# A change to a kernel

A Trainium2 kernel in raw Bass. Each change is traced through the code before it is run; then its result is given, and at the end why.

## The inputs

From the reference program:

~~~python
D_MODEL = 1024
BATCH = 1
SEQ = 256
DEPTH = 1
HEAD_DIM = 64
RMS_EPS = 1e-6
NEG_INF = -1e30
ATTN_SCALE = HEAD_DIM ** -0.5
POOL_WIDTH = 512
POOL_GROUPS = 4
POOL_GROUP_DIM = POOL_WIDTH // POOL_GROUPS
POOL_WINDOWS = (2, 4, 8, 16)
SWA_Q_HEADS = 8
SWA_KV_HEADS = 2
SWA_GROUP = SWA_Q_HEADS // SWA_KV_HEADS
SWA_WINDOW = 128
SWA_BLOCK = 128
SWA_WIDTH = SWA_Q_HEADS * HEAD_DIM
SWA_KV_WIDTH = SWA_KV_HEADS * HEAD_DIM
MOBA_HEADS = 8
MOBA_BLOCK = 256
MOBA_TOPK = 3
MOBA_Q_CHUNK = 64
MOBA_WIDTH = MOBA_HEADS * HEAD_DIM
N_BRANCH = 3
IN_SIZES = (POOL_WIDTH, POOL_WIDTH,
            SWA_WIDTH, SWA_KV_WIDTH, SWA_KV_WIDTH, SWA_WIDTH,
            MOBA_WIDTH, MOBA_WIDTH, MOBA_WIDTH, MOBA_WIDTH,
            N_BRANCH * D_MODEL)
IN_WIDTH = sum(IN_SIZES)
N_FOX_HEADS = 8
N_SB_HEADS = 8
FOX_WIDTH = N_FOX_HEADS * HEAD_DIM
SB_WIDTH = N_SB_HEADS * HEAD_DIM
N_GROUPS = 4
EXPERTS_PER_GROUP = 4
N_EXPERTS = N_GROUPS * EXPERTS_PER_GROUP
TOP_K_EXPERTS = 2
N_MOD = 6
def setup_inputs(seed=0):
    out = dict(first_inputs(seed))
    for name, value in second_inputs(seed + 1).items():
        if name != "x":
            out[name + "_2"] = value
    return out
def setup_inputs(seed=0):
    import zlib
    import numpy as np
    out = dict(_drawn_inputs(seed))
    spreads = {}
    factors = {'sink_logits': 8.0,
     'ada_b_2': 3.33,
     'norm1_g_2': 8.0,
     'b_forget_2': 8.0,
     'norm2_g_2': 5.529,
     'router_group_b_2': 8.0,
     'router_expert_b_2': 8.0,
     'final_g_2': 2.802}
    for name, (base, spread) in spreads.items():
        noise = np.random.default_rng([zlib.crc32(name.encode()), seed]).standard_normal(out[name].shape)
        drawn = base * np.exp(spread * noise) if base else spread * noise
        out[name] = jnp.asarray(drawn.astype(out[name].dtype))
    for name, factor in factors.items():
        out[name] = (out[name] * factor).astype(out[name].dtype)
    return out
~~~

## The kernel

This version passes the check below. Parts that the changes do not touch are left out, as marked.

~~~python
from contextlib import ExitStack
import numpy as np
import concourse.bass as bass
from concourse import mybir
F32 = mybir.dt.float32
F32R = mybir.dt.float32r
I32 = mybir.dt.int32
ALU = mybir.AluOpType
ACT = mybir.ActivationFunctionType
X = mybir.AxisListType.X
LN_EXP, SILU_SET = "natural_log_exp_and_others", "silu_and_others"
P = 128
T = 256
TT = T // P
D = 1024
KD = D // P
HD = 64
W512 = 512
# ... lines 19 to 25 left out
SLOTS = 64
# ... lines 27 to 31 left out
SPLIT = 4
POOL_FROM = 1
FIRST = ("cv",)
PIECES = (1, 0, 2, 3)
ADA_EARLY = 8
IN1 = dict(ax=0, az=512, bq=1024, bkv=1536, bz=1792, cq=2304, ck=2816, cv=3328, cz=3840, gate=4352)
IN2 = dict(qa=0, ka=512, va=1024, fa=1536, qb=1544, kb=2056, vb=2568, gate=3080)
VEC = {}
# ... lines 40 to 42 left out
    VEC[_name] = slice(_at, _at + _n)
    _at += _n
N_VEC = _at
CON = {}
# ... lines 47 to 69 left out
def plan():
    steps = []
    unit = lambda *u: steps.append(("unit",) + u)
    def unit_and_heads(u, n):
        if n == 2:
            steps.append(("begin",) + u)
            heads(todo)
        unit(*u)
# ... lines 78 to 87 stand in the diff
        if ada_due:
            unit("mod", ada_due.pop(0))
        if ada and not mod_only:
# ... lines 91 to 106 left out
    for name in ("cz", "bz", "az", "ax", "cq", "ck"):
        unit("fm", name, 0)
        unit("fm", name, 1)
        if name in ("ax", "ck"):
            some_ada()
# ... lines 112 to 119 stand in the diff
    for n, (u, entering) in enumerate(seq):
        unit_and_heads(u, entering)
# ... lines 122 to 131 stand in the diff
            some_ada()
    assert not todo
    steps += [("sigmoid", 16), ("y_split", "b"), ("fa_split",), ("y_split_low", "b")]
# ... lines 135 to 173 left out
            some_ada()
    some_ada(mod_only=True)
    unit("fa",)
# ... lines 177 to 184 stand in the diff
           (("proj", "f", 0, 1), 1), (("proj", "f", 1, 0), 0), (("proj", "f", 1, 1), 0)]
    for u, n in seq:
        unit_and_heads(u, n)
# ... lines 188 to 218 left out
    split = []
    for s in steps:
        split += [c for c in chunk_of(s) if c[0] != "ada" and c not in split]
    places, before = [], {}
# ... lines 223 to 231 left out
    for m, (place, first_use) in enumerate(places):
        if split[m] == FIRST:
            continue
        for i, q in enumerate(PIECES):
            at = min([place + i * (first_use - place) // (2 * SPLIT)] + [p for p, _ in places[m + 1:m + 2]])
# ... lines 237 to 240 left out
    steps = [x for i, s in enumerate(steps) for x in before.get(i, []) + [s]]
# ... lines 242 to 277 left out
def last_reader(chunk, first=False):
# ... lines 279 to 288 left out
    return slots, loads, uses, sorted((at, s) for s, at in enumerate(free))
SLOTS_OF_CHUNKS, LOADS_OF_SLOT, DENSE_LOADS, SLOTS_LEFT = place_chunks()
# ... lines 291 to 302 left out
def two_block_kernel(nc, a, out):
# ... lines 304 to 308 left out
    with ExitStack() as ctx:
        def sb(name, shape, dt=F32):
            return ctx.enter_context(nc.sbuf_tensor(name, shape, dt))
        def sem(name):
            return ctx.enter_context(nc.semaphore(name))
        rounded = {}
        def two_names(name, shape):
            at = -(-nc.sbuf_base // 32) * 32
            t = sb(name, shape)
# ... lines 318 to 332 stand in the diff
        probT = attn[:, 2:4, :]
        stat = sb("stat", [P, 10, 9])
        hstat = sb("hstat", [P, 2, 12])
        mod = sb("mod", [P, 2 * N_MOD, 4])
        aff = sb("aff", [P, 2, KD])
        c_wide = sb("c_wide", [P, KD, 32])
# ... lines 339 to 345 stand in the diff
        xn = gate_tm[:, 0]
# ... lines 347 to 352 stand in the diff
        fm4 = lambda at: work[:, at:at + 1024].rearrange("p (n t) -> p n t", n=4)
        y_high = dict(c=fm4(0), b=fm4(1024), a=fm4(2048), f=fm4(0), s=fm4(1024))
        y_low = {br: mixed[:, i] for br, i in dict(c=0, b=1, a=2, f=0, s=1).items()}
# ... lines 356 to 359 left out
        qm, km, vm, qs = fm4(0), fm4(1024), tm2(2048), fm4(3072)
        kb2, vb2 = gates[:, 16:20, :], gates[:, 20:24, :].rearrange("p k t -> p (k t)").rearrange("p (t n) -> p t n", t=TT)
        kvs = work[:, 4096:4608]
        soft = mixed[:, 2, 0:3, :].rearrange("p k t -> p (k t)").rearrange("p (b n) -> p b n", b=2)
# ... lines 364 to 374 left out
        psum = ctx.enter_context(nc.psum_tensor("psum", [P, 8, W512], F32))
        bank = [psum[:, i, :] for i in range(8)]
        unit_bank, o_bank, score_bank, trans_bank = bank[0:3], bank[3], bank[4:6], bank[6:8]
        out_bank = bank[0:4]
        gu_bank, x_bank = bank[4:6], bank[6:8]
        cs = lambda name: con[:, CON[name]]
        ident, ones = cs("ident"), cs("ones")
        x_loaded = [sem(f"x_loaded{t}") for t in range(TT)]
        ident_loaded = sem("ident_loaded")
        con_loaded = sem("con_loaded")
# ... lines 385 to 416 left out
        scores_done = sem("scores_done")
        scores_masked = sem("scores_masked")
        max_ready = sem("max_ready")
        exp_done = sem("exp_done")
        probs_ready = sem("probs_ready")
        pt_done = sem("pt_done")
        stick_ready = sem("stick_ready")
        pt_evicted = sem("pt_evicted")
        o_done = sem("o_done")
        o_evicted = sem("o_evicted")
# ... lines 427 to 432 stand in the diff
        sel_ready = sem("sel_ready")
        rounds_ready = sem("rounds_ready")
        dve_chain = sem("dve_chain")
# ... lines 436 to 460 left out
        def evicted(u):
            return (act_evicted if evictor(u) == "act" else dve_evicted), evict_count(u)
# ... lines 463 to 505 left out
        def _(sp):
# ... lines 507 to 516 left out
            first = slot(FIRST).rearrange("p (k n) -> p k n", n=W512)
            for q in pieces(FIRST):
                rows = slice(q * KD // SPLIT, (q + 1) * KD // SPLIT)
                sp.dma_start(first[:, rows, :], chunk_source(FIRST)[:, rows, :]).then_inc(first_loaded[q], 16)
            for n, c in enumerate(CHUNKS):
# ... lines 522 to 525 left out
                at, last_use = SLOTS_OF_CHUNKS[n]
# ... lines 527 to 604 left out
        def _(pe):
# ... lines 606 to 621 left out
            def unit(n, u, halves):
# ... lines 623 to 690 left out
                elif kind == "proj":
                    _, br, t, half = u
# ... lines 693 to 698 left out
                elif kind == "mT":
                    _, blk, t, half = u
                    pe.wait_ge(*evicted(("proj", "a" if blk == 1 else "s", t, half)))
# ... lines 702 to 704 left out
                elif kind == "wout":
                    _, blk, t, half = u
                    w = parts(("wout", blk, half), W512)
                    pe.wait_ge(*evicted(("mT", blk, t, 1)))
# ... lines 709 to 712 left out
                elif kind == "FT":
                    pe.wait_ge(fox_ready, 1)
# ... lines 715 to 717 left out
                elif kind == "logit":
                    t = u[1]
                    for k in range(KD):
                        if k % 4 == 0:
                            pe.wait_ge(*evicted(("hT", 2, t, k // 4)))
# ... lines 723 to 735 left out
            def operands(h):
                if h < 8:
# ... lines 738 to 800 stand in the diff
                                        skip_group_check=True)
            rank_bank = (len(UNITS) - 1) % 3
            EARLY_RESIDUALS = [i for i in range(4) if i != rank_bank][-2:]
            n, begun = 0, False
            for s in STEPS:
                if s == ("unit", "rank"):
                    pe.wait_ge(o_evicted, 16)
                    pe.wait_ge(act_evicted, evict_count([u for u in UNITS if evictor(u) == "act"][-1]))
                    pe.wait_ge(*evicted(("logit", 1)))
# ... lines 810 to 911 left out
        def _(act_e):
            links = [0]
            def link(ins):
                links[0] += 1
                ins.then_inc(act_chain, 1)
                act_e.wait_ge(act_chain, links[0])
# ... lines 918 to 1005 left out
            def probs(h):
                s = score[:, h % 2, :]
                if h < 24:
                    st = hstat[:, h % 2, :]
                    act_e.wait_ge(max_ready, h + 1)
                    if 8 <= h < 16:
                        nc.scalar.activation(st[:, 4:6], st[:, 0:2], ACT.Exp, bias=vec[:, VEC["sink"]][:, h - 8:h - 7])
                    nc.scalar.activation(s[:, 0:P], s[:, 0:P], ACT.Exp, bias=st[:, 0:1], accum_out=st[:, 2:3])
                    nc.scalar.activation(s[:, P:384], s[:, P:384], ACT.Exp, bias=st[:, 1:2], accum_out=st[:, 3:4])\
                      .then_inc(exp_done, 1)
                else:
                    z = soft[:, h % 2, :]
                    act_e.wait_ge(scores_masked, h + 1)
                    if h >= 26:
                        act_e.wait_ge(pt_done, h - 1)
                    else:
                        act_e.wait_ge(unit_done, UNITS.index(("proj", "a", 1, 1)) + 1)
                    link(nc.scalar.activation(z, s, ACT.Abs))
                    link(nc.scalar.activation(z, z, ACT.Exp, scale=-1.0))
                    nc.scalar.activation(z, z, ACT.Ln, bias=1.0).then_inc(exp_done, 1)
# ... lines 1026 to 1032 stand in the diff
                else:
                    act_e.wait_ge(stick_ready, h - 23)
                    nc.scalar.activation(probT[:, h % 2, :], score[:, h % 2, :], ACT.Exp).then_inc(pt_evicted, 1)
            def sigmoid(first_tile):
                block = 2 if first_tile < 16 and gates_made[0] >= 3 else 1
                units = [u for u in UNITS if u[0] == "tm" and u[1] in [f"{'gh'[block - 1]}{first_tile // 4 + i}" for i in range(2)]]
# ... lines 1039 to 1045 left out
            def split(c, q):
# ... lines 1047 to 1054 left out
                nc.scalar.activation(as_rounded(high(c)[:, piece]), src[:, piece], ACT.Copy).then_inc(chunk_hi, 1)
            def y_split(br):
                if br == "a":
                    act_e.wait_ge(*evicted(("mix", 1)))
                act_e.wait_ge(o_evicted, dict(a=4, c=4, b=8, f=12, s=16)[br])
                nc.scalar.activation(as_rounded(y_high[br]), y_low[br], ACT.Copy).then_inc(y_hi, 1)
            def load_final_g(i):
                if i == 0:
# ... lines 1063 to 1069 stand in the diff
                act_e.wait_ge(small_loaded, 16 * 3)
                nc.scalar.activation(as_rounded(fa_hi[:, :, :]), fa_w[:, :, :], ACT.Copy).then_inc(fa_hi_ready, 1)
            def logf():
# ... lines 1073 to 1075 left out
                nc.scalar.activation(fox[:, 1, :], fox[:, 2, :], ACT.Ln, bias=1.0).then_inc(fox_log, 1)
            n = 0
            for s in STEPS:
                if s[0] == "unit":
                    unit(n, s[1:])
                    n += 1
                elif s[0] == "norm":
# ... lines 1083 to 1092 stand in the diff
                    act_e.wait_ge(group_shifted, 1)
                    nc.scalar.activation(rt[:, 100:140], rt[:, 100:140], ACT.Exp).then_inc(group_exp, 1)
            def xg_half(it):
# ... lines 1096 to 1105 left out
            with act_e.Fori(0, rounds) as r:
                with act_e.Fori(0, PAIRS) as pair:
                    it = r * PAIRS + pair
                    for e in range(2):
                        act_e.wait_ge(gu_done, it * 2 + e + 1)
                        nc.scalar.activation(sil[HD:P, e, :], gu_bank[e][0:HD, :], ACT.Silu).then_inc(silu_done, 1)
# ... lines 1112 to 1116 left out
                    for half in range(2):
# ... lines 1118 to 1123 left out
                        nc.scalar.activation(as_rounded(y_high_pair[:, cols]), y_pair[:, cols], ACT.Copy).then_inc(y_high_ready, 1)
# ... lines 1125 to 1127 left out
        def _(pool_e):
            for s in STEPS:
                if s[0] == "split" and not low_on_dve(*s[1:]):
                    _, c, q = s
# ... lines 1132 to 1136 left out
        def _(dve):
            v = nc.vector
            links = [0]
            def link(ins):
                links[0] += 1
                ins.then_inc(dve_chain, 1)
                dve.wait_ge(dve_chain, links[0])
            dve.wait_ge(c_exp, 1)
            link(v.tensor_scalar(c_tmp[:, 1, :], c_tmp[:, 0, :], 1.0, None, ALU.add))
            link(v.reciprocal(c_tmp[:, 0, :], c_tmp[:, 1, :]))
# ... lines 1147 to 1153 stand in the diff
                dve.wait_ge(half_sumsq_ready, HALF_NORMS.index((n, t)) + 1)
                v.tensor_scalar(s[:, 8:9], s[:, 6:7], 1.0 / D, EPS, ALU.mult, ALU.add).then_inc(half_mean_ready, 1)
            def norm(n, t):
# ... lines 1157 to 1163 left out
                v.tensor_scalar(s[:, 1:2], s[:, 0:1], 1.0 / D, eps, ALU.mult, ALU.add).then_inc(ms_ready, 1)
# ... lines 1165 to 1178 left out
                else:
# ... lines 1180 to 1186 left out
                    v.tensor_scalar(xn[:, t, :], x_res[:, t, :], rstd, None, ALU.mult).then_inc(xn_ready, 1)
            def unit(n, u):
# ... lines 1189 to 1202 left out
                if kind == "hT" and u[1] == 0:
                    _, _, t, half = u
                    rows, cols = slice(4 * half, 4 * half + 4), slice(t * P, (t + 1) * P)
                    last = v.tensor_tensor(as_rounded(hT_lo[:, rows, cols]), b.rearrange("p (k t) -> p k t", k=4),
                                           was_rounded(hT[:, rows, cols]), ALU.subtract)
                elif kind == "hT":
                    _, norm_i, t, half = u
# ... lines 1210 to 1220 left out
                    if norm_i == 1:
                        link(last)
                        rows = slice(4 * half, 4 * half + 4), slice(t * P, (t + 1) * P)
                        last = v.tensor_tensor(as_rounded(hT_lo[:, rows[0], rows[1]]), hT_lo[:, rows[0], rows[1]],
                                               was_rounded(hT[:, rows[0], rows[1]]), ALU.subtract)
                elif kind == "mT":
                    _, blk, t, half = u
# ... lines 1228 to 1242 left out
                elif kind == "mod":
                    c = u[1]
                    if c // 2 in (2, 5):
                        dve.wait_ge(gate_rows_loaded, 16)
                        row = gate_rows[:, c // 2 == 5, (c % 2) * W512:(c % 2 + 1) * W512]
# ... lines 1248 to 1251 left out
                elif kind == "proj":
                    _, br, t, half = u
                    place = dict(c=2, b=1, a=0, f=0, s=1)
                    at = lambda br: gate_tm[:, place[br], t, half * W512:(half + 1) * W512]
# ... lines 1256 to 1261 left out
                elif kind == "wout":
                    _, blk, t, half = u
# ... lines 1264 to 1266 left out
                    else:
                        dve.wait_ge(dve_evicted, evict_count(u) - 1)
                        link(v.tensor_tensor(tmp, b[:, :], gate_rows[:, 0, half * W512:(half + 1) * W512], ALU.mult))
                        last = v.tensor_tensor(x, x, tmp, ALU.add)
                elif kind == "logit":
# ... lines 1272 to 1278 stand in the diff
                    pos = rt[:, 300:336].rearrange("p (t e) -> p t e", t=TT)
                    sel = rt[:, 0:32].rearrange("p (t e) -> p t e", t=TT)
                    link(v.scalar_tensor_tensor(pos[:, :, 0:16], b[:, 0:32].rearrange("p (t e) -> p t e", t=TT), 1.0,
# ... lines 1282 to 1286 left out
            def pool():
                dve.wait_ge(*evicted(("fm", "ax", 1)))
# ... lines 1289 to 1302 left out
            def split_low(c, q):
# ... lines 1304 to 1307 left out
            def y_split_low(br):
                dve.wait_ge(y_hi, Y_SPLITS.index(br) + 1)
                v.tensor_tensor(as_rounded(y_low[br]), y_low[br], was_rounded(y_high[br]), ALU.subtract).then_inc(y_split_done, 1)
            def fa_split():
                dve.wait_ge(fa_hi_ready, 1)
                v.tensor_tensor(as_rounded(fa_w[:, :, :]), fa_w[:, :, :], was_rounded(fa_hi[:, :, :]), ALU.subtract).then_inc(fa_split_done, 1)
            def mods(i):
                c = (2, 8)[i]
                dve.wait_ge(*evicted(("mod", c + 1)))
# ... lines 1317 to 1329 stand in the diff
                    else:
                        dve.wait_ge(pt_evicted, h - 1)
                mask = cs("mask_causal" if h < 8 or 16 <= h < 24 else "mask_swa" if h < 16 else "mask_strict")
                if 16 <= h < 24:
                    v.scalar_tensor_tensor(s[:, 0:P], b[:, 0:P], foxT[:, 0, h - 16:h - 15], mask[:, 0:P], ALU.add, ALU.add)
                    v.scalar_tensor_tensor(s[:, P:384], b[:, P:384], foxT[:, 1, h - 16:h - 15], mask[:, P:384], ALU.add, ALU.add)\
# ... lines 1336 to 1374 stand in the diff
            def logf():
                dve.wait_ge(fox_log, 1)
# ... lines 1377 to 1382 stand in the diff
                more = rt[:, scratch:scratch + 16 * n].rearrange("p (n i j) -> p n i j", n=n, i=4)
                same = rt[:, scratch + 16 * n:scratch + 32 * n].rearrange("p (n i j) -> p n i j", n=n, i=4)
                tie = cs("tie").rearrange("p (i j) -> p i j", i=4).unsqueeze(1).to_broadcast([P, n, 4, 4])
                v.tensor_tensor(more, other, own, ALU.is_gt)
                link(v.tensor_tensor(same, other, own, ALU.is_equal))
                link(v.tensor_tensor(same, same, tie, ALU.mult))
# ... lines 1389 to 1395 stand in the diff
            def route():
                dve.wait_ge(*evicted(("logit", 1)))
                fours = TT + TT * 4
# ... lines 1399 to 1413 left out
                v.tensor_tensor(sel, two, top.unsqueeze(2).to_broadcast([P, 8, 4]), ALU.mult).then_inc(sel_ready, 1)
# ... lines 1415 to 1430 left out
            def slots():
                dve.wait_ge(*evicted(("rank",)))
# ... lines 1433 to 1438 left out
                v.tensor_scalar(n_rounds[:, :], r[:, 3:4], 1.0, None, ALU.add).then_inc(rounds_ready, 1)
# ... lines 1440 to 1442 left out
            def columns(ap, pair):
                return ap[:, :, bass.ds(pair * 2, 2)].unsqueeze(3).to_broadcast([P, TT, 2, SLOTS])
            n = 0
            for s in STEPS:
# ... lines 1447 to 1454 stand in the diff
                for k in range(4, KD):
                    last = v.tensor_scalar(xg[:, k, :], x_bank[1][:, (k - 4) * P:(k - 3) * P], aff[:, 1, k:k + 1],
                                           mod[:, 7, k - 4:k - 3], ALU.mult, ALU.add)
# ... lines 1458 to 1460 left out
            def combined(it, pair, first=False):
# ... lines 1462 to 1464 left out
                v.tensor_tensor(combine, onehot, columns(comb, pair), ALU.mult).then_inc(combine_ready, 1)
            def slots_turned(it, odd):
                dve.wait_ge(combT_done, it + 1)
                turned = x_bank[0][:, 0:T]
                for e in range(2):
                    v.tensor_reduce(weight[HD:P, e:e + 1], turned[e * SLOTS:(e + 1) * SLOTS, :], X, ALU.add)
                v.tensor_scalar(as_rounded(slotT[odd]), turned, 0.0, None, ALU.not_equal).then_inc(slotT_ready, 1)
# ... lines 1472 to 1477 left out
            v.tensor_copy(as_rounded(y_high_pair), y_pair).then_inc(y_high_ready, 2)
            dve.wait_ge(y_high_ready, 2)
            v.tensor_tensor(as_rounded(y_pair), y_pair, was_rounded(y_high_pair), ALU.subtract).then_inc(y_ready, 2)
            def expert_pair(it, pair, odd):
                dve.wait_ge(gather_done, it * 2 + 2)
                dve.wait_ge(combine_ready, it + 1)
                v.tensor_tensor(onehot, iota, columns(pos, pair + 1), ALU.is_equal).then_inc(onehot_ready, 1)
                combined(it + 1, pair + 1)
                for e in range(2):
                    dve.wait_ge(silu_done, it * 2 + e + 1)
                    v.scalar_tensor_tensor(act[e * SLOTS:(e + 1) * SLOTS, :], sil[HD:P, e, :], weight[HD:P, e:e + 1],
                                           gu_bank[e][HD:P, :], ALU.mult, ALU.mult).then_inc(act_ready, 1)
# ... lines 1490 to 1492 left out
                for e in range(2):
                    dve.wait_ge(down_done, it * 2 + e + 1)
                    rows = slice(e * SLOTS, (e + 1) * SLOTS)
# ... lines 1496 to 1505 left out
            with dve.Fori(0, rounds) as r:
# ... lines 1507 to 1510 left out
                v.tensor_scalar(pos, pos, -float(SLOTS), None, ALU.add).then_inc(pos_moved, 1)
                dve.wait_ge(pos_moved, r + 1)
            for t in range(TT):
                norm(4, t)
def by_partition(w):
    return np.ascontiguousarray(w.reshape(-1, P, w.shape[1]).transpose(1, 0, 2).reshape(P, -1))
# ... lines 1517 to 1530 stand in the diff
    else:
        w, at = ((inp["w_in"], IN1["gate"]) if c[0][0] == "g" else (inp["w_in_2"], IN2["gate"]))
        at += W512 * int(c[0][1])
    return w[0][:, at:at + W512]
def kernel(**inputs):
    import concourse.bacc as bacc
    from concourse.bass_utils import run_bass_kernel_spmd
    inp = {k: np.asarray(v) for k, v in inputs.items()}
    columns = lambda v: v.reshape(-1, P).T
    rows = lambda v: np.broadcast_to(v.reshape(1, -1), (P, v.size))
    forget = np.zeros((P, 1), np.float32)
    forget[0:8, 0] = inp["b_forget_2"][0]
# ... lines 1543 to 1549 stand in the diff
    arrays["chunks"] = np.stack([by_partition(chunk_weights(inp, c)) for c in WIDE_CHUNKS])
    arrays["w_bkv"] = by_partition(chunk_weights(inp, ("bkv",)))
    for n in ("expert_w_gate_2", "expert_w_up_2", "expert_w_down_2"):
# ... lines 1553 to 1567 left out
~~~

## The check

Each version is built for the chip and then run in the instruction-level simulator with its race detector on. The run must end, and the outputs must be finite and agree with the reference within bounds. A version can fail by a data race, a semaphore race, a deadlock, NaN or inf, wrong values, a read of memory that it has not written, or a refusal by the build. The simulator fills memory that was never written with NaN and refuses most reads of bytes that still belong to an earlier tile.

## Change 1, to the kernel above

~~~diff
--- before.py
+++ after.py
@@ -78,10 +78,14 @@
         heads(todo, min(n, 1))
     def heads(todo, n=1):
         for _ in range(n):
-            h = todo.pop(0)
-            for kind, g in (("S", h), ("T", h - 1), ("V", h - 2)):
-                if first <= g < last:
-                    steps.append((kind, g))
+            steps.extend(todo.pop(0))
+    def pairs_of_heads(first):
+        turns = [[("S", first), ("P", first)], []]
+        for p in range(first, first + 8):
+            more = p + 1 < first + 8
+            turns.append([("S", p + 1)] * more + [("T", p)] + [("P", p + 1)] * more)
+            turns.append([("V", p)])
+        return turns
     ada = list(range(2 * N_MOD))
     ada_due = []
     def some_ada(mod_only=False):
@@ -112,8 +116,7 @@
         if name == "ax":
             steps.append(("pool",))
     steps.append(("load_final_g", 0))
-    first, last = 0, 16
-    todo = list(range(0, 18))
+    todo = pairs_of_heads(0)
     seq = [(("fm", "bq", 0), 1), (("fm", "bq", 1), 1), (("bkv",), 1), (("mix", 0), 0), (("mix", 1), 0)]
     seq += [(("tm", f"g{i}", t), 2 if (i, t) in ((2, 0), (3, 0), (0, 0)) else 1) for i in (4, 5, 2, 3, 0, 1) for t in range(TT)]
     low_due = None
@@ -122,10 +125,10 @@
         if low_due:
             steps.append(("y_split_low", low_due))
             low_due = None
-        if n == 10:
+        if n == 11:
             steps.append(("y_split", "c"))
             low_due = "c"
-        if n == 11:
+        if n == 12:
             steps.append(("y_split", "a"))
             low_due = "a"
         if u in (("bkv",), ("tm", "g5", 1), ("tm", "g3", 1)):
@@ -177,8 +180,7 @@
     steps.append(("logf",))
     unit("fm", "qb", 0)
     unit("FT",)
-    first, last = 16, 32
-    todo = list(range(16, 34))
+    todo = pairs_of_heads(8)
     seq = [(("fm", "qb", 1), 1), (("fm", "kb", 0), 1), (("fm", "kb", 1), 2), (("tm", "h0", 0), 1),
            (("tm", "h0", 1), 2), (("tm", "h1", 0), 1), (("tm", "h1", 1), 2), (("tm", "h2", 0), 1),
            (("tm", "h2", 1), 2), (("tm", "h3", 0), 1), (("tm", "h3", 1), 2), (("proj", "f", 0, 0), 1),
@@ -318,15 +320,15 @@
             rounded[name] = nc.alloc_sbuf_tensor_at(name + "_rounded", shape, F32R, offset=at)
             return t
         shared = dict(hT=[P, KD, T], work=[P, 6656], mixed=[P, 3, 4, T],
-                      gates=[P, 24, T], fa_w=[P, KD, 8], fa_hi=[P, KD, 8], x_res=[P, TT, D])
+                      gates=[P, 24, T], fa_w=[P, KD, 8], fa_hi=[P, KD, 8], x_res=[P, TT, D],
+                      sig=[P, 2, W512], fox_pick=[104, 8])
         ring = [two_names(f"ring{i}", [P, CHUNK]) for i in range(RING + 2)]
-        hT, work, mixed, gates, fa_w, fa_hi, x_res = (two_names(n, shape) for n, shape in shared.items())
+        hT, work, mixed, gates, fa_w, fa_hi, x_res, sig, fox_pick = (two_names(n, shape) for n, shape in shared.items())
         as_rounded = lambda ap: bass.AP(rounded[ap.tensor.name], ap.offset, ap.ap)
         was_rounded = lambda ap: as_rounded(ap).bitcast(F32)
         con = sb("con", [P, N_CON])
         vec = sb("vec", [P, N_VEC])
         gate_rows = sb("gate_rows", [P, 2, D])
-        sig = sb("sig", [P, 2, W512])
         ada_acc = sb("ada_acc", [P, W512])
         attn = sb("attn", [P, 4, 384])
         score = attn[:, 0:2, :]
@@ -339,7 +341,6 @@
         c_tmp = sb("c_tmp", [P, 2, KD])
         pw = sb("pw", [P, 4, P])
         rt_w = sb("rt_w", [P, KD, 20])
-        fox_neg_ident = sb("fox_neg_ident", [8, 8])
         foxT = sb("foxT", [P, TT, 8])
         n_rounds = sb("n_rounds", [P, 1], I32)
         gate_tm = gates[:, :, :].rearrange("p k t -> p (k t)").rearrange("p (b t f) -> p b t f", b=3, t=TT)
@@ -347,6 +348,7 @@
         fin_g = sig[:, :, :].rearrange("p h n -> p (h n)")
         norm_rows = fin_g
         fox = sig[0:8, :, :].rearrange("p h n -> p (h n)").rearrange("p (r t) -> p r t", r=4)
+        fox_split = sig[0:104, :, :].rearrange("p h n -> p (h n)")[:, 0:384]
         tmp = attn[:, :, :].rearrange("p b n -> p (b n)")[:, D:D + W512]
         junk = attn[:, :, :].rearrange("p b n -> p (b n)")[:, 0:D]
         hT_lo = work[:, 4608:6656].rearrange("p (k t) -> p k t", k=KD)
@@ -427,6 +429,7 @@
         fox_abs = sem("fox_abs")
         fox_log = sem("fox_log")
         fox_ready = sem("fox_ready")
+        fox_split_done = sem("fox_split_done")
         mods_ready = sem("mods_ready")
         group_shifted = sem("group_shifted")
         group_exp = sem("group_exp")
@@ -738,63 +741,72 @@
                     lo = HD * (h % 2)
                     return qm[lo:lo + HD, h // 2], km[lo:lo + HD, h // 2], [vm[:, t, h * HD:(h + 1) * HD] for t in range(TT)]
                 if h < 16:
-                    g = (h - 8) // 4
-                    lo = HD * g
-                    return (qs[lo:lo + HD, (h - 8) % 4], kvs[lo:lo + HD, 0:T],
-                            [kvs[:, T + t * P + g * HD:T + t * P + (g + 1) * HD] for t in range(TT)])
+                    lo = HD * (h % 2)
+                    return (qs[lo:lo + HD, (h - 8) // 2], kvs[lo:lo + HD, 0:T],
+                            [kvs[:, T + t * P + lo:T + t * P + lo + HD] for t in range(TT)])
                 i = h % 8
                 lo = HD * (i % 2)
                 q, k, v = (qm, km, vm) if h < 24 else (qs, kb2, vb2)
                 return q[lo:lo + HD, i // 2], k[lo:lo + HD, i // 2], [v[:, t, i * HD:(i + 1) * HD] for t in range(TT)]
-            def wait_operands(h):
-                if h in (0, 8, 16, 24):
+            def wait_operands(p):
+                if p % 4 == 0:
                     for u in ((("fm", "cq", 1), ("fm", "ck", 1)), (("fm", "bq", 1), ("bkv",)),
-                              (("fm", "qa", 1), ("fm", "ka", 1), ("FT",)), (("fm", "qb", 1), ("fm", "kb", 1)))[h // 8]:
+                              (("fm", "qa", 1), ("fm", "ka", 1), ("FT",)), (("fm", "qb", 1), ("fm", "kb", 1)))[p // 4]:
                         pe.wait_ge(*evicted(u))
-            def scores(h):
-                wait_operands(h)
-                if h >= 2:
-                    pe.wait_ge(scores_masked, h - 1)
-                b = score_bank[h % 2]
-                q, k, _ = operands(h)
-                if h < 24:
-                    fox_head = 16 <= h
+                if p == 8:
+                    pe.wait_ge(fox_split_done, 1)
+            def scores(p):
+                wait_operands(p)
+                if p:
+                    pe.wait_ge(scores_masked, 2 * p)
+                pair = [(score_bank[h % 2],) + operands(h)[0:2] for h in (2 * p, 2 * p + 1)]
+                if p < 12:
+                    fox_pair = 8 <= p
+                    if fox_pair:
+                        for h in (2 * p, 2 * p + 1):
+                            rows = slice(HD * (h % 2), HD * (h % 2) + 40)
+                            nc.tensor.matmul(score_bank[h % 2][:, 0:384],
+                                             as_rounded(fox_pick[rows, h - 16:h - 15]).to_broadcast([40, P]),
+                                             as_rounded(fox_split[rows]), start=True, stop=False, skip_group_check=True)
                     for t, (lo, n) in enumerate(((0, P), (P, T))):
-                        last = nc.tensor.matmul(b[:, lo:lo + n], q[:, t * P:(t + 1) * P], k[:, 0:n],
-                                                start=True, stop=not fox_head)
-                        if fox_head:
-                            row = fox_neg_ident[:, h - 16:h - 15].to_broadcast([8, P])
-                            last = nc.tensor.matmul(b[:, lo:lo + n], row, fox[:, 2, 0:n], start=False, stop=True)
+                        for b, q, k in pair:
+                            last = nc.tensor.matmul(b[:, lo:lo + n], q[:, t * P:(t + 1) * P], k[:, 0:n],
+                                                    start=not fox_pair, stop=True, skip_group_check=True)
                 else:
-                    nc.tensor.matmul(b[:, 0:T], k[:, 0:P], q[:, 0:T], start=True, stop=True)
-                    last = nc.tensor.matmul(b[:, T:T + P], k[:, P:T], q[:, P:T], start=True, stop=True)
+                    for b, q, k in pair:
+                        nc.tensor.matmul(b[:, 0:T], k[:, 0:P], q[:, 0:T], start=True, stop=True)
+                    for b, q, k in pair:
+                        last = nc.tensor.matmul(b[:, T:T + P], k[:, P:T], q[:, P:T], start=True, stop=True)
                 last.then_inc(scores_done, 1)
-            def turn(h):
-                b = trans_bank[h % 2]
-                if h >= 2:
-                    pe.wait_ge(pt_evicted, h - 1)
-                pe.wait_ge(probs_ready, h + 1)
-                if h < 24:
-                    for j in range(3):
-                        last = nc.tensor.transpose(b[:, j * P:(j + 1) * P], score[:, h % 2, j * P:(j + 1) * P], ident)
-                else:
-                    nc.tensor.matmul(b[:, 0:384], cs("suffix"), soft[:, h % 2, :], start=True, stop=False,
+            def turn(p):
+                for h in (2 * p, 2 * p + 1):
+                    b = trans_bank[h % 2]
+                    if p:
+                        pe.wait_ge(pt_evicted, h - 1)
+                    pe.wait_ge(probs_ready, h + 1)
+                    if p < 12:
+                        for j in range(3):
+                            last = nc.tensor.transpose(b[:, j * P:(j + 1) * P], score[:, h % 2, j * P:(j + 1) * P], ident)
+                    else:
+                        nc.tensor.matmul(b[:, 0:384], cs("suffix"), soft[:, h % 2, :], start=True, stop=False,
+                                         skip_group_check=True)
+                        last = nc.tensor.matmul(b[:, P:T], ones[:, 0:P], soft[:, h % 2, T:T + P], start=False, stop=True,
+                                                skip_group_check=True)
+                    last.then_inc(pt_done, 1)
+            def values(p):
+                if p % 4 == 0:
+                    pe.wait_ge(*evicted((("tm", "cv", 1), ("bkv",), ("tm", "va", 1), ("tm", "vb", 1))[p // 4]))
+                if p:
+                    pe.wait_ge(o_evicted, p)
+                pe.wait_ge(pt_evicted, 2 * p + 2)
+                pair = [(h % 2, o_bank[HD * (h % 2):HD * (h % 2) + HD, :], operands(h)[2]) for h in (2 * p, 2 * p + 1)]
+                for at, o, v in pair:
+                    nc.tensor.matmul(o[:, 0:T], v[0], probT[:, at, 0:T], start=True, stop=False,
                                      skip_group_check=True)
-                    last = nc.tensor.matmul(b[:, P:T], ones[:, 0:P], soft[:, h % 2, T:T + P], start=False, stop=True,
+                for at, o, v in pair:
+                    last = nc.tensor.matmul(o[:, P:T], v[1], probT[:, at, T:T + P], start=False, stop=True,
                                             skip_group_check=True)
-                last.then_inc(pt_done, 1)
-            def values(h):
-                if h in (0, 8, 16, 24):
-                    pe.wait_ge(*evicted((("tm", "cv", 1), ("bkv",), ("tm", "va", 1), ("tm", "vb", 1))[h // 8]))
-                if h % 2 == 0 and h >= 2:
-                    pe.wait_ge(o_evicted, h // 2)
-                pe.wait_ge(pt_evicted, h + 1)
-                _, _, v = operands(h)
-                o = o_bank[HD * (h % 2):HD * (h % 2) + HD, :]
-                nc.tensor.matmul(o[:, 0:T], v[0], probT[:, h % 2, 0:T], start=True, stop=False,
-                                 skip_group_check=True)
-                nc.tensor.matmul(o[:, P:T], v[1], probT[:, h % 2, T:T + P], start=False, stop=True,
-                                 skip_group_check=True).then_inc(o_done, 1)
+                last.then_inc(o_done, 1)
             def residual(n):
                 t, half = n // 2, n % 2
                 return nc.tensor.matmul(out_bank[n], ident, x_res[:, t, half * W512:(half + 1) * W512], start=True, stop=True,
@@ -1026,7 +1038,7 @@
             def turned(h):
                 act_e.wait_ge(pt_done, h + 1)
                 if h >= 2:
-                    act_e.wait_ge(o_done, h - 1)
+                    act_e.wait_ge(o_done, h // 2)
                 if h < 24:
                     nc.scalar.activation(probT[:, h % 2, :], trans_bank[h % 2][:, 0:384], ACT.Copy)\
                       .then_inc(pt_evicted, 1)
@@ -1063,7 +1075,7 @@
                     act_e.wait_ge(*evicted(SILU_UNITS[-1]))
                     act_e.dma_start(fin_g, a["fin1"]).then_inc(fin1_loaded, 16)
                 else:
-                    act_e.wait_ge(scores_done, 24)
+                    act_e.wait_ge(scores_done, 12)
                     act_e.wait_ge(scores_masked, 24)
                     act_e.dma_start(fin_g, a["fin2"]).then_inc(fin2_loaded, 16)
             def fa_split():
@@ -1083,10 +1095,12 @@
                     norm(s[1], s[2])
                 elif s[0] in ("norm_half", "sigmoid", "split", "y_split", "fa_split", "load_final_g"):
                     dict(norm_half=norm_half, load_final_g=load_final_g, sigmoid=sigmoid, split=split, y_split=y_split, fa_split=fa_split)[s[0]](*s[1:])
-                elif s[0] == "S":
-                    probs(s[1])
+                elif s[0] == "P":
+                    probs(2 * s[1])
+                    probs(2 * s[1] + 1)
                 elif s[0] == "T":
-                    turned(s[1])
+                    turned(2 * s[1])
+                    turned(2 * s[1] + 1)
                 elif s[0] == "logf":
                     logf()
                 elif s[0] == "route":
@@ -1147,7 +1161,9 @@
             link(v.memset(c_wide[:, :, :], 0.0))
             v.tensor_tensor(c_wide[:, :, 0], c_tmp[:, 0, :], vec[:, VEC["c"]], ALU.mult).then_inc(c_ready, 1)
             dve.wait_ge(ident_loaded, 16)
-            v.tensor_scalar(fox_neg_ident[:, :], ident[0:8, 0:8], -1.0, None, ALU.mult)
+            picked = hstat[0:104, 0, 0:8]
+            link(v.tensor_reduce(picked, ident[0:104, :].rearrange("p (b j) -> p j b", b=4)[:, 0:8, :], X, ALU.add))
+            v.tensor_scalar(as_rounded(fox_pick[:, :]), picked, -1.0, None, ALU.mult)
             norms_on_xn = [0]
             def norm_half(n, t):
                 s = stat[:, NORMS.index((n, t)), :]
@@ -1272,7 +1288,7 @@
                     t = u[1]
                     rb = vec[:, VEC["router_b"]]
                     if t == 0:
-                        dve.wait_ge(o_done, 32)
+                        dve.wait_ge(o_done, 16)
                     v.tensor_tensor(rt[:, 32 + 4 * t:36 + 4 * t], b[:, 0:4], rb[:, 0:4], ALU.add)
                     last = v.tensor_tensor(rt[:, 40 + 16 * t:56 + 16 * t], b[:, 4:20], rb[:, 4:20], ALU.add)
                 elif kind == "rank":
@@ -1317,13 +1333,9 @@
                 g = vec[:, VEC["norm1_g" if i == 0 else "norm2_g"]]
                 v.scalar_tensor_tensor(aff[:, i, :], mod[:, c:c + 2, :].rearrange("p c j -> p (c j)"), 1.0, g,
                                        ALU.add, ALU.mult).then_inc(mods_ready, 1)
-            def probs(h):
+            def masked(h):
                 s = score[:, h % 2, :]
-                st = hstat[:, h % 2, :]
                 b = score_bank[h % 2]
-                dve.wait_ge(scores_done, h + 1)
-                if h == 0:
-                    dve.wait_ge(con_loaded, 16)
                 if h >= 2:
                     if h - 2 < 24:
                         dve.wait_ge(pt_done, h - 1)
@@ -1336,39 +1348,49 @@
                      .then_inc(scores_masked, 1)
                 else:
                     v.tensor_tensor(s, b[:, 0:384], mask, ALU.add).then_inc(scores_masked, 1)
-                dve.wait_ge(scores_masked, h + 1)
-                if h < 24:
-                    ins = v.tensor_reduce(st[:, 0:1], s[:, 0:P], X, ALU.max, negate=True)
-                    ins = v.tensor_reduce(st[:, 1:2], s[:, P:384], X, ALU.max, negate=True)
-                    if 8 <= h < 16:
-                        link(ins)
-                        link(v.tensor_scalar(st[:, 8:9], vec[:, VEC["sink"]][:, h - 8:h - 7], -1.0, None, ALU.mult))
-                        ins = v.tensor_scalar(st[:, 0:2], st[:, 0:2], st[:, 8:9], None, ALU.min)
-                    ins.then_inc(max_ready, 1)
+            def probs(p):
+                dve.wait_ge(scores_done, p + 1)
+                if p == 0:
+                    dve.wait_ge(con_loaded, 16)
+                pair = (2 * p, 2 * p + 1)
+                for h in pair:
+                    masked(h)
+                for h in pair:
+                    s, st = score[:, h % 2, :], hstat[:, h % 2, :]
+                    dve.wait_ge(scores_masked, h + 1)
+                    if h < 24:
+                        ins = v.tensor_reduce(st[:, 0:1], s[:, 0:P], X, ALU.max, negate=True)
+                        ins = v.tensor_reduce(st[:, 1:2], s[:, P:384], X, ALU.max, negate=True)
+                        if 8 <= h < 16:
+                            link(ins)
+                            link(v.tensor_scalar(st[:, 8:9], vec[:, VEC["sink"]][:, h - 8:h - 7], -1.0, None, ALU.mult))
+                            ins = v.tensor_scalar(st[:, 0:2], st[:, 0:2], st[:, 8:9], None, ALU.min)
+                        ins.then_inc(max_ready, 1)
+                for h in pair:
+                    s, st = score[:, h % 2, :], hstat[:, h % 2, :]
                     dve.wait_ge(exp_done, h + 1)
-                    if 8 <= h < 16:
-                        link(v.tensor_tensor(st[:, 2:4], st[:, 2:4], st[:, 4:6], ALU.add))
-                    link(v.reciprocal(st[:, 6:8], st[:, 2:4]))
-                    v.tensor_scalar(s[:, 0:P], s[:, 0:P], st[:, 6:7], None, ALU.mult)
-                    v.tensor_scalar(s[:, P:384], s[:, P:384], st[:, 7:8], None, ALU.mult).then_inc(probs_ready, 1)
-                else:
-                    dve.wait_ge(exp_done, h + 1)
-                    z = soft[:, h % 2, :]
-                    v.scalar_tensor_tensor(z, s, 0.0, z, ALU.max, ALU.add).then_inc(probs_ready, 1)
-            def turned(h):
-                if h >= 24:
-                    dve.wait_ge(pt_done, h + 1)
-                    s = score[:, h % 2, :]
-                    v.tensor_tensor(s, s, trans_bank[h % 2][:, 0:384], ALU.subtract).then_inc(stick_ready, 1)
-            def outputs(h):
-                if h % 2 == 0:
-                    return
-                dve.wait_ge(o_done, h + 1)
-                mixer = (0, 1, 0, 1)[h // 8]
-                y = mixed[:, mixer, (h % 8) // 2, :]
-                if h < 16:
-                    if h in (1, 9):
-                        dve.wait_ge(*evicted(("fm", "cz" if h == 1 else "bz", 1)))
+                    if h < 24:
+                        if 8 <= h < 16:
+                            link(v.tensor_tensor(st[:, 2:4], st[:, 2:4], st[:, 4:6], ALU.add))
+                        link(v.reciprocal(st[:, 6:8], st[:, 2:4]))
+                        v.tensor_scalar(s[:, 0:P], s[:, 0:P], st[:, 6:7], None, ALU.mult)
+                        v.tensor_scalar(s[:, P:384], s[:, P:384], st[:, 7:8], None, ALU.mult).then_inc(probs_ready, 1)
+                    else:
+                        z = soft[:, h % 2, :]
+                        v.scalar_tensor_tensor(z, s, 0.0, z, ALU.max, ALU.add).then_inc(probs_ready, 1)
+            def turned(p):
+                for h in (2 * p, 2 * p + 1):
+                    if h >= 24:
+                        dve.wait_ge(pt_done, h + 1)
+                        s = score[:, h % 2, :]
+                        v.tensor_tensor(s, s, trans_bank[h % 2][:, 0:384], ALU.subtract).then_inc(stick_ready, 1)
+            def outputs(p):
+                dve.wait_ge(o_done, p + 1)
+                mixer = (0, 1, 0, 1)[p // 4]
+                y = mixed[:, mixer, p % 4, :]
+                if p < 8:
+                    if p in (0, 4):
+                        dve.wait_ge(*evicted(("fm", "cz" if p == 0 else "bz", 1)))
                     v.tensor_tensor(y, o_bank[:, 0:T], y, ALU.mult).then_inc(o_evicted, 1)
                 else:
                     v.tensor_copy(y, o_bank[:, 0:T]).then_inc(o_evicted, 1)
@@ -1377,6 +1399,16 @@
                 link(v.scalar_tensor_tensor(fox[:, 3, :], fox[:, 0, :], 0.0, fox[:, 1, :], ALU.min, ALU.subtract))
                 v.tensor_tensor_scan(fox[:, 2, :], ones[0:8, 0:1].to_broadcast([8, T]), fox[:, 3, :], 0.0, ALU.mult, ALU.add)\
                  .then_inc(fox_ready, 1)
+                zeros = cs("mask_causal")[0:104, P:T].unsqueeze(1).to_broadcast([104, 3, P])
+                link(v.tensor_copy(as_rounded(fox_split).rearrange("p (a b) -> p a b", a=3), zeros))
+                dve.wait_ge(fox_ready, 1)
+                high_at, low_at = fox_split[0:8], fox_split[32:40]
+                v.tensor_copy(as_rounded(high_at[:, 0:P]), fox[:, 2, 0:P])
+                link(v.tensor_copy(as_rounded(high_at[:, P:384]), fox[:, 2, :]))
+                v.tensor_tensor(as_rounded(low_at[:, 0:P]), fox[:, 2, 0:P], was_rounded(high_at[:, 0:P]), ALU.subtract)
+                link(v.tensor_tensor(as_rounded(low_at[:, P:384]), fox[:, 2, :], was_rounded(high_at[:, P:384]), ALU.subtract))
+                v.tensor_copy(as_rounded(fox_split[HD:HD + 8]), was_rounded(high_at))
+                v.tensor_copy(as_rounded(fox_split[HD + 32:HD + 40]), was_rounded(low_at)).then_inc(fox_split_done, 1)
             def ranks(dst, logits, n, scratch):
                 other = logits.unsqueeze(2).to_broadcast([P, n, 4, 4])
                 own = logits.unsqueeze(3).to_broadcast([P, n, 4, 4])
@@ -1389,7 +1421,7 @@
                 link(v.tensor_tensor(more, more, same, ALU.add))
                 link(v.tensor_reduce(dst, more, X, ALU.add))
             def zero():
-                dve.wait_ge(o_done, 32)
+                dve.wait_ge(o_done, 16)
                 v.memset(y_pair, 0.0).then_inc(gated_ready, 2)
                 link(v.memset(slotT[1], 0.0))
                 v.tensor_copy(as_rounded(slotT[1]), slotT[1]).then_inc(slotT_ready, 1)
@@ -1447,8 +1479,8 @@
                 if s[0] == "unit":
                     unit(n, s[1:])
                     n += 1
-                elif s[0] not in ("begin", "split", "y_split", "sigmoid", "load_final_g"):
-                    dict(norm_half=norm_half, split_low=split_low, y_split_low=y_split_low, fa_split=fa_split, norm=norm, S=probs, T=turned, V=outputs, pool=pool, mods=mods, logf=logf,
+                elif s[0] not in ("begin", "S", "split", "y_split", "sigmoid", "load_final_g"):
+                    dict(norm_half=norm_half, split_low=split_low, y_split_low=y_split_low, fa_split=fa_split, norm=norm, P=probs, T=turned, V=outputs, pool=pool, mods=mods, logf=logf,
                          zero=zero, route=route, slots=slots)[s[0]](*s[1:])
             def xg_half(it):
                 dve.wait_ge(gather_done, it * 2 + 2)
@@ -1517,14 +1549,16 @@
 def chunk_weights(inp, c):
     if c[0] == "ada":
         w, at = inp["ada_w_2"], c[1] * W512
+    elif c == ("proj", "b"):
+        return inp["w_proj_b"][0].reshape(2, 4, HD, D).transpose(1, 0, 2, 3).reshape(W512, D)
     elif c[0] == "proj":
-        return inp[dict(a="w_proj_a", b="w_proj_b", c="w_proj_c", f="w_branch_fox_2", s="w_branch_sb_2")[c[1]]][0]
+        return inp[dict(a="w_proj_a", c="w_proj_c", f="w_branch_fox_2", s="w_branch_sb_2")[c[1]]][0]
     elif c[0] == "wout":
         w, at = inp[("w_out", "w_out_2")[c[1] - 1]], c[2] * W512
     elif c[0] == "bkv":
         return inp["w_in"][0][:, IN1["bkv"]:IN1["bkv"] + 256]
-    elif c[0] == "bq":
-        w = inp["w_in"][0][:, IN1["bq"]:IN1["bq"] + W512]
+    elif c[0] in ("bq", "bz"):
+        w = inp["w_in"][0][:, IN1[c[0]]:IN1[c[0]] + W512]
         return w.reshape(D, 2, 4, HD).transpose(0, 2, 1, 3).reshape(D, W512)
     elif c[0] in IN1 or c[0] in IN2:
         w, at = (inp["w_in"], IN1[c[0]]) if c[0] in IN1 else (inp["w_in_2"], IN2[c[0]])
@@ -1543,7 +1577,7 @@
     router_b = np.concatenate([inp["router_group_b_2"][0], inp["router_expert_b_2"][0]])
     vec = np.concatenate([np.full((P, 1), EPS, np.float32), columns(inp["norm_g"]), columns(inp["norm1_g_2"]), columns(inp["norm2_g_2"]),
                           columns(inp["c_2"]), columns(inp["pool_scale"]), columns(inp["ada_b_2"]), forget,
-                          rows(inp["sink_logits"]), rows(router_b)], 1)
+                          rows(inp["sink_logits"].reshape(2, 4).T), rows(router_b)], 1)
     ada_b = inp["ada_b_2"].reshape(N_MOD, D)
     arrays = {n: np.ascontiguousarray(inp[n]) for n in ("x", "pool_w")}
     arrays["con"] = constants()
~~~

### Trace

1. The diff, in order.
 - `plan`: `pairs_of_heads` builds turns of S, P, T and V steps per pair; the y_split positions move from n = 10, 11 to 11, 12.
 - Buffers: `sig` and `fox_pick` [104, 8] gain rounded names, `fox_neg_ident` goes, and `fox_split` views `sig[0:104]` columns 0:384. New semaphore `fox_split_done`.
 - PE: `operands` for heads 8–15; `scores`, `turn` and `values` by pair. `scores_done` and `o_done` rise once per pair, so 16 each.
 - ACT: P and T steps; waits become `o_done, h // 2` and `scores_done, 12`.
 - DVE: `fox_pick`, `masked`, `probs`, `turned`, `outputs`, `logf`; `o_done` waits become 16.
 - Host: `bz`, `proj b` and the sinks are permuted.

2. Turn counts. Two initial turns plus 2·8 give 18. The first seq enters 3 before the `tm` units, then 12 units with three doubled give 15: 18, so `assert not todo` holds. The second seq sums 1+1+2+1+2+1+2+1+2+1+2+1+1 = 18. V3 is turn index 9, the tenth; cumulative turns are 9 after n = 9 and 10 after n = 10. `y_split c` at n = 11 therefore follows V3, and its wait `o_evicted` 4 is met by an earlier step.

3. Could the new step order deadlock? First trip: S0, P0, then S1, T0, P1, V0. S1 waits `scores_masked` 2, which P0 supplies. In P0 the DVE masks heads 0 and 1, emits `max_ready` 1 and 2, and only then waits `exp_done`; ACT needs exactly those. T0 waits `probs_ready` 1 and 2. P1's `masked(2)` waits `pt_done` 1, from T0. V0 waits `pt_evicted` 2. Middle trip, p = 12: T12 waits `pt_evicted` 23 and 24, from pair 11; DVE and ACT then exchange `stick_ready` 1 and 2. `masked(26)` waits `pt_evicted` 25, from T12. Last trip: T15 waits `pt_evicted` 29 and 30, and V15 waits `o_evicted` 15 and `pt_evicted` 32. Each wait points to an earlier step, or within one step to an instruction not behind it. ACT's new `scores_done, 12` is met by S11, in the seventh turn of the second set; the old S23 stood in the eighth, so the unprinted placement of `load_final_g` gains slack.

4. Are buffers reused too early? `turned(h)` on ACT waits `o_done` h//2: for h = 2p and 2p+1 that is p, so V(p−1) has read both halves of `probT`. Score banks are rewritten after both heads are masked. `trans_bank` is rewritten after `pt_evicted` h−1. `o_bank` waits `o_evicted` p. One increment on the pair's last matmul covers both heads, because the Trainium skill's tensor engine page states that matmuls complete in program order.

5. PSUM bits and tiles. Question: does interleaving two heads break accumulation? In `values`, the two outputs sit in partitions 0–63 and 64–127 of `o_bank`; the skill's PSUM page gives zero regions per bank and quadrant, so one start does not clear the other's bits. Both use all 128 contraction rows, so they are column tiles, which may share a bank. In `scores`, even heads use rows from 0 in `score_bank[0]` and odd heads rows from 64 in `score_bank[1]`, now also for SWA since lo = HD*(h % 2). No two row tiles meet in one bank. For fox, the pick matmul starts columns 0:384 and both q·k matmuls add with start False; each column is covered once.

6. Fox operands. `picked` sums `ident[p, 32b + j]` over b, giving 1 where p % 32 == j and j < 8; `fox_pick` is minus that over rows 0:104. The link orders the reduce before the rounding write. For head 16, rows 0:40 pick row 0 (high) and row 32 (low); for head 17, rows 64:104 pick 65 and 97. All rows of `fox_split` are first written from `mask_causal[0:104, P:T]`, the block of queries 128–255 against keys 0–127, where a causal mask blocks nothing; its definition is left out, but the layout follows from adding `mask[:, P:384]` to the second tile. So gap rows such as 8:32 hold zeros, not NaN.

7. Does zeroing `sig` destroy `fox`? `fox` rows are columns 0:256, 256:512, 512:768 and 768:1024. `fox_split` takes 0:384, so it overlaps `fox` 0 and part of 1. Both are read by the linked op producing `fox[:, 3]`, finished before the zero copy. `fox[:, 2]`, read by the high and low copies, lies outside; the DVE waits `fox_ready` before reading it. High writes are linked before the low subtraction, and low writes before the copies to rows 64 and 96. Starts 0, 32, 64 and 96 are quadrant bases, and the subtraction's two inputs both start at partition 0, so the different-quadrant hazard does not arise.

8. Who else uses `sig` rows 8:104? The old fox writes already took rows 0:8 of the same tensor after the norm rows were used; the reload waits `scores_done` 12 and `scores_masked` 24, after the last fox read. PE waits `fox_split_done` at p = 8, and `fox_pick` was written earlier on the same DVE queue. Both operands of the new matmul are F32R, with 384 ≤ 512 output columns. The broadcast stationary is a zero step; the old code used one too in F32, and the skill does not say anything against it for F32R.

9. Values: `bq` columns are ordered (j, g), so `qs[64g, j]` is head 4g + j, reached at h = 8 + 2j + g. K and V take group g = h % 2. The sinks, `reshape(2, 4).T`, put head 4g + j at index 2j + g. The output lands in `mixed[64g.., 1, j]`; `bz` has the same column order and `proj b` rows become (j, g, hd). For g = 1, j = 2: h = 13, sink index 5 holds head 6, and projection rows 320:384 hold head 6. Consistent. Fox columns 0:P and P:384 hold F[0:128] and F[0:256], matching the two query tiles.

10. Left out: PE's dispatch, which must skip P, and the exact proj chunk tuple. The proj branch returns a full 512×1024 matrix, consistent with ("proj", br). Growth in SBUF is nil: `fox_pick` replaces an 8-column tensor.

11. Weighing. No trip showed an unordered access, a missing increment or a permutation mismatch. The riskiest new access is PE's read of `fox_split`, closed by `pe.wait_ge(fox_split_done, 1)` after the zero fill. Forecast: the check should pass, with the residual doubt in the unprinted dispatch and builder rules for the broadcast F32R operand.

Verdict before the run: it passes the check (chance of passing: 82 in 100).

### Result

The version passed the check. It also gave the right result on a Trainium2 chip.

## Why change 1 passed

A near version failed with a data race:

~~~text
PsumBankConflict: PSUM bank conflict (core 0): PE WRITE(psum) and the earlier PE WRITE(psum) both use PSUM bank 5, partitions 0-31, and nothing orders them: the earlier instruction is PE instruction #2010 and engine PE is only synchronized with PE instructions through #1960. PSUM collision: two Tensor Engine matmuls from different row tiles (stationary operands at SBUF partitions 0 and 64, tiling mode 64x128) write the same PSUM bank quadrant (partitions 0-127 and 0-127) without ordering. The PE array runs different row tiles of one tiling mode concurrently; on trn2 this is NRT error 1004 (PSUM_COLLISION) at 4 or more fp32 columns per matmul and silently wrong sums at 1-2 columns.
[cut]
~~~

From that version to this one:

~~~diff
--- before.py
+++ after.py
@@ -322,5 +322,5 @@
         shared = dict(hT=[P, KD, T], work=[P, 6656], mixed=[P, 3, 4, T],
                       gates=[P, 24, T], fa_w=[P, KD, 8], fa_hi=[P, KD, 8], x_res=[P, TT, D],
-                      sig=[P, 2, W512], fox_pick=[40, 8])
+                      sig=[P, 2, W512], fox_pick=[104, 8])
         ring = [two_names(f"ring{i}", [P, CHUNK]) for i in range(RING + 2)]
         hT, work, mixed, gates, fa_w, fa_hi, x_res, sig, fox_pick = (two_names(n, shape) for n, shape in shared.items())
@@ -349,5 +349,5 @@
         norm_rows = fin_g
         fox = sig[0:8, :, :].rearrange("p h n -> p (h n)").rearrange("p (r t) -> p r t", r=4)
-        fox_split = sig[0:40, 0, 0:384]
+        fox_split = sig[0:104, :, :].rearrange("p h n -> p (h n)")[:, 0:384]
         tmp = attn[:, :, :].rearrange("p b n -> p (b n)")[:, D:D + W512]
         junk = attn[:, :, :].rearrange("p b n -> p (b n)")[:, 0:D]
@@ -765,7 +765,8 @@
                     if fox_pair:
                         for h in (2 * p, 2 * p + 1):
+                            rows = slice(HD * (h % 2), HD * (h % 2) + 40)
                             nc.tensor.matmul(score_bank[h % 2][:, 0:384],
-                                             as_rounded(fox_pick[:, h - 16:h - 15]).to_broadcast([40, P]),
-                                             as_rounded(fox_split), start=True, stop=False, skip_group_check=True)
+                                             as_rounded(fox_pick[rows, h - 16:h - 15]).to_broadcast([40, P]),
+                                             as_rounded(fox_split[rows]), start=True, stop=False, skip_group_check=True)
                     for t, (lo, n) in enumerate(((0, P), (P, T))):
                         for b, q, k in pair:
@@ -1161,5 +1162,7 @@
             v.tensor_tensor(c_wide[:, :, 0], c_tmp[:, 0, :], vec[:, VEC["c"]], ALU.mult).then_inc(c_ready, 1)
             dve.wait_ge(ident_loaded, 16)
-            v.scalar_tensor_tensor(as_rounded(fox_pick[:, :]), ident[0:40, 0:8], -1.0, ident[0:40, 32:40], ALU.mult, ALU.subtract)
+            picked = hstat[0:104, 0, 0:8]
+            link(v.tensor_reduce(picked, ident[0:104, :].rearrange("p (b j) -> p j b", b=4)[:, 0:8, :], X, ALU.add))
+            v.tensor_scalar(as_rounded(fox_pick[:, :]), picked, -1.0, None, ALU.mult)
             norms_on_xn = [0]
             def norm_half(n, t):
@@ -1397,5 +1400,5 @@
                 v.tensor_tensor_scan(fox[:, 2, :], ones[0:8, 0:1].to_broadcast([8, T]), fox[:, 3, :], 0.0, ALU.mult, ALU.add)\
                  .then_inc(fox_ready, 1)
-                zeros = cs("mask_causal")[0:40, P:T].unsqueeze(1).to_broadcast([40, 3, P])
+                zeros = cs("mask_causal")[0:104, P:T].unsqueeze(1).to_broadcast([104, 3, P])
                 link(v.tensor_copy(as_rounded(fox_split).rearrange("p (a b) -> p a b", a=3), zeros))
                 dve.wait_ge(fox_ready, 1)
@@ -1404,6 +1407,7 @@
                 link(v.tensor_copy(as_rounded(high_at[:, P:384]), fox[:, 2, :]))
                 v.tensor_tensor(as_rounded(low_at[:, 0:P]), fox[:, 2, 0:P], was_rounded(high_at[:, 0:P]), ALU.subtract)
-                v.tensor_tensor(as_rounded(low_at[:, P:384]), fox[:, 2, :], was_rounded(high_at[:, P:384]), ALU.subtract)\
-                 .then_inc(fox_split_done, 1)
+                link(v.tensor_tensor(as_rounded(low_at[:, P:384]), fox[:, 2, :], was_rounded(high_at[:, P:384]), ALU.subtract))
+                v.tensor_copy(as_rounded(fox_split[HD:HD + 8]), was_rounded(high_at))
+                v.tensor_copy(as_rounded(fox_split[HD + 32:HD + 40]), was_rounded(low_at)).then_inc(fox_split_done, 1)
             def ranks(dst, logits, n, scratch):
                 other = logits.unsqueeze(2).to_broadcast([P, n, 4, 4])
~~~

The easiest place to break was the fox bias matmul, which shares a score bank with the q·k matmuls that add to it. For odd heads, q and k start at partition 64 (`lo = HD * (i % 2)`) and write `score_bank[1]`, which is bank 5.

In the near version the bias used `fox_pick[:, h - 16:h - 15]` and a `fox_split` of rows 0:40 for both heads. Its stationary operand therefore started at partition 0. The message names PE writes in bank 5 with stationary operands "at SBUF partitions 0 and 64, tiling mode 64x128". The likely pair is an odd head's bias and its q·k.

The rule is in the message and on the skill's PSUM page: different row tiles of one tiling mode may not write one bank quadrant at the same time. Here no semaphore separates the two matmuls.

This version's `rows = slice(HD * (h % 2), HD * (h % 2) + 40)` puts the odd bias at 64:104, the same row tile as its q·k. Other differing lines supply those rows: `fox_pick=[104, 8]`, the `fox_split` view over `sig[0:104]`, the four-block reduce into `picked`, zeros over 104 partitions, and the copies to `HD` and `HD + 32`, signalled by `fox_split_done`.

The original kernel also mixed row 0 with row 64, but its bias had 8 rows. A different tiling mode probably kept the hazard away there; no message states it.

The trace in hindsight. The forecast was right. Steps 5 and 6 decided it together: "No two row tiles meet in one bank", and rows 64:104 for head 17. Step 5 did not test the bias matmul's row tile against q·k explicitly, and step 11 called the `fox_split` read the riskiest access, while the near version broke on row tiles. The recounts hold: 18 turns twice, `pt_evicted` 29 and 30 at T15, sink index 5 for head 6. 

Steps 6, 8 and 10 rested in part on left-out lines: the `mask_causal` contents, earlier uses of `sig`, and PE's dispatch. The result settles those for this run, along with the F32R broadcast operand.

To carry over. When a matmul with a wider contraction is added to an accumulation group on trn2, compare the start partitions of every stationary operand that writes the bank. Row tiles of one tiling mode must not differ in one bank quadrant without ordering.
